# A change to a kernel

A Trainium2 kernel in raw Bass. Each change is traced through the code before it is run; then its result is given, and at the end why.

## The inputs

From the reference program:

~~~python
D_MODEL = 1024
BATCH = 1
SEQ = 512
DEPTH = 1
GRID_W = 64
HEAD_DIM = 64
N_HEADS_DIL = 8
N_HEADS_NA = 8
WIDTH_DIL = N_HEADS_DIL * HEAD_DIM
WIDTH_NA = N_HEADS_NA * HEAD_DIM
DIL_PATTERNS = ((128, 1), (512, 4), (2048, 16))
QUERY_BLOCK = 64
NA_ROWS_MAX = 8
NA_COLS = 16
T5_BUCKETS = 32
T5_MAX_DISTANCE = 1024
D_FF = 2816
CONV_WIDTH = 3
RMS_EPS = 1e-6
IN_SPLITS = (WIDTH_DIL, WIDTH_DIL, WIDTH_DIL, WIDTH_NA, WIDTH_NA, WIDTH_NA, D_MODEL, D_MODEL)
IN_COLS = sum(IN_SPLITS)
DEPTH_2 = 2
CTX_LEN = 256
N_BRANCH = 3
BRANCH_W = 1024
Q_BLOCK = 128
EPS = 1e-6
ROPE_BASE = 10000.0
NEG_INF = -1e30
MLA_HEADS = 8
MLA_NOPE = 64
MLA_ROPE = 32
MLA_V = 128
MLA_Q_RANK = 384
MLA_KV_RANK = 256
DIFF_HEADS = 8
DIFF_HD = 64
DIFF_V = 2 * DIFF_HD
SWA_HEADS = 16
SWA_KV_HEADS = 4
SWA_GROUP = SWA_HEADS // SWA_KV_HEADS
SWA_HD = 64
WINDOW = 128
D_IN = sum(IN_SPLITS_2)
_drawn_inputs = setup_inputs
def setup_inputs(seed=0):
    out = dict(first_inputs(seed))
    for name, value in second_inputs(seed + 1).items():
        if name != "x":
            out[name + "_2"] = value
    return out
def setup_inputs(seed=0):
    import zlib
    import numpy as np
    out = dict(_drawn_inputs(seed))
    spreads = {}
    factors = {'g_mix': 8.0,
     'g_ffn': 3.898,
     'conv_b': 8.0,
     'g_final': 2.714,
     'b_mod_2': 5.188,
     'norm_g_2': 5.635,
     'mla_q_norm_2': 8.0,
     'mla_kv_norm_2': 8.0,
     'diff_lq1_2': 2.911,
     'diff_lk1_2': 8.0,
     'diff_lk2_2': 6.283,
     'diff_subln_2': 8.0,
     'swa_sink_2': 8.0,
     'final_norm_2': 2.865}
    for name, (base, spread) in spreads.items():
        noise = np.random.default_rng([zlib.crc32(name.encode()), seed]).standard_normal(out[name].shape)
        drawn = base * np.exp(spread * noise) if base else spread * noise
        out[name] = __import__('jax').numpy.asarray(drawn.astype(out[name].dtype))
    for name, factor in factors.items():
        out[name] = (out[name] * factor).astype(out[name].dtype)
    return out
~~~

## The kernel

This version passes the check below. Parts that the changes do not touch are left out, as marked.

~~~python
import math
from contextlib import ExitStack
import numpy as np
import concourse.bass as bass
from concourse import mybir
F32 = mybir.dt.float32
F32R = mybir.dt.float32r
ACT = mybir.ActivationFunctionType
ALU = mybir.AluOpType
AXX = mybir.AxisListType.X
D = 1024
NK = D // 128
LAT = 512
# ... lines 14 to 17 left out
NEG = -1.0e30
# ... lines 19 to 23 left out
V_BADA, V_GMIX, V_C, V_C2, V_CC, V_BMOD = 0, 48, 56, 64, 72, 80
# ... lines 25 to 41 left out
    c["colmask"] = np.tile(np.where(ok, 0.0, NEG), (2, 1)).astype(np.float32)
# ... lines 43 to 52 left out
    c["cos_hd"] = np.tile(np.cos(ah), (4, 1)).astype(np.float32)
    c["sin_hd"] = np.tile(np.sin(ah), (4, 1)).astype(np.float32)
    am = angles(32)
    c["cos_mla"] = np.concatenate([np.ones((64, LAT)), np.tile(np.cos(am), (2, 1))]).astype(np.float32)
    c["sin_mla"] = np.concatenate([np.zeros((64, LAT)), np.tile(np.sin(am), (2, 1))]).astype(np.float32)
# ... lines 58 to 70 left out
class Stage:
    def __init__(self, kind, **kw):
        self.kind = kind
        self.p = kw
        self.base = {}
    def __getitem__(self, key):
        return self.p.get(key)
    def at(self, base):
        self.base = dict(base)
        return self
# ... lines 81 to 85 left out
def plan():
    st = [Stage("setup"), Stage("mod"), Stage("norm", what="h1", nk=8, size=D, ctx=False)]
    units = dict(n=4, nh=3, subs=1, cq=False, first=True, unroll=1)
# ... lines 89 to 94 left out
        ni, nc = (6, 8) if cq else (4, 6)
# ... lines 96 to 111 left out
    keys = ("h n square added square_mm rstd scaled high low_row lat_sq lat_ss lat_rs lat_ri lat_sp lat_n rinv spread fin down_ev x_t mm_ev rope_in rope_mm roped q_mm k_mm k_out q_out kv_ev kv_low vt_in vt_mm v_ev z_ev tanh scores maxed exped normed "
# ... lines 113 to 118 stand in the diff
        s.index = i
        k = s.kind
        if k == "norm":
# ... lines 122 to 175 left out
def program(nc, w, out, scratch_t5, scratch_na, rows_t5, rows_na):
    stages, totals = plan()
    ctx = ExitStack()
    with ctx:
        def sb(name, shape, dt=F32):
            return ctx.enter_context(nc.sbuf_tensor(name, shape, dt))
# ... lines 182 to 188 left out
        YM = sb("y_and_merged", [128, 24 * TOK])
# ... lines 190 to 206 left out
        PP = sb("probs", [128, 5120])
        PT = sb("probsT", [128, 2, LAT])
        VT = sb("vectors", [128, 356])
        ident = sb("ident", [128, 128])
        ones = sb("ones", [128, 128])
        TAB = {k: sb(k, list(w["const_" + k].shape)) for k in
               ("colmask", "cos_hd", "sin_hd", "cos_mla", "sin_mla", "rot_hd", "rot_mla")}
        MLAST = sb("mask_last", [128, 512])
        MOD = sb("mod", [128, 96, 2])
        MB = sb("mod_buffers", [128, 640])
        CS = MB[:, 0:512].rearrange("p (c k m) -> p c k m", c=2, k=NK)
        PICK = sb("pick", [128, 2])
        MP = MB[:, 512:640]
        AC = sb("norm_scale", [128, 6, NK])
        GS = sb("subln", [128, 2])
        NLAM = sb("neg_lambda", [128, 2])
        LT = sb("lambda_parts", [128, 4])
        SK = sb("sink", [128, 2, 16])
        NSK = sb("neg_sink", [128, 2, 16])
        REL = sb("rel_bias_and_one", [33, 8])
# ... lines 227 to 234 left out
        PS = ctx.enter_context(nc.psum_tensor("ps", [128, 4096], F32))
        def bank(b, n=512, lo=0):
            return PS[:, 512 * b + lo:512 * b + lo + n]
# ... lines 238 to 248 left out
        WMOD = YM[:, 0:16 * D].rearrange("p (s k m) -> p s k m", s=4, k=NK)
        VROW = PP[:, 2048:2432].rearrange("p (a d) -> p a d", a=3)
        RPB = MLAST[:, 384:512]
        T5V = PP[:, 2560:3584]
        OH = PP[:, 3584:4608]
        MPS = PP[:, 3584:4608].rearrange("p (s n) -> p s n", s=2)
        LAMV = PP[:, 4608:5120].rearrange("p (l a d) -> p l a d", l=2, a=4)
        def sem(name):
            return ctx.enter_context(nc.semaphore(name))
        S = {k: sem("s_" + k) for k in totals if k not in ("h", "n")}
        s_raw = [sem("s_raw0"), sem("s_raw1")]
        s_plain = [sem("s_plain0"), sem("s_plain1")]
        s_high = sem("s_whigh")
        s_low = sem("s_wlow")
        s_h = sem("s_split_done")
        s_n = sem("s_plain_done")
        s_load = sem("s_load")
# ... lines 266 to 271 stand in the diff
        s_vecs = sem("s_vecs")
        s_lam = sem("s_lam")
        s_vec = sem("s_vec")
        s_rpb = sem("s_rpb")
        s_t5 = sem("s_t5")
        s_na = sem("s_na")
        s_fence = {e: sem("s_fence_" + e) for e in ("pe", "act", "dve")}
        s_wmod = [sem(f"s_wmod{j}") for j in range(4)]
        s_mod = sem("s_mod")
        s_cs = sem("s_cs")
        s_out = sem("s_out")
        s_mask = sem("s_mask")
        s_ref = sem("s_ref")
        win1 = w["w_in"][0].rearrange("(k p) m -> p k m", p=128)
# ... lines 286 to 306 left out
        def load_split(sp, s, t, per, off, parts):
            if not isinstance(t, int) or s.base["h"] + t * per + off >= 2:
                sp.wait_ge(s_low, cnt(s, "h", t, per, off - 1))
            k = slot(s, "h", off) if not isinstance(t, int) else (s.base["h"] + t * per + off) % 2
            for dst, src in parts:
                sp.dma_start(WRAW[:, k, dst[0], dst[1]], src).then_inc(s_raw[k], 16)
        def cols(wv, c0, n=128, at=0):
            return [((slice(4 * a, 4 * a + 4), slice(at, at + n)), wv[:, 4 * a:4 * a + 4, bass.ds(c0, n)]) for a in (1, 0)]
# ... lines 315 to 323 left out
        def sp_setup(sp, s):
# ... lines 325 to 348 left out
            sp.wait_ge(s_rpb, 16)
            sp.dma_start(rows_na, RPB[0:120, :]).then_inc(s_rpb, 16)
        def act_tables(act):
            x = w["x"][0].rearrange("(a p) d -> p a d", p=128)
            for a in range(4):
                act.dma_start(XROWS[a], x[:, a, :]).then_inc(s_x, 16)
# ... lines 355 to 357 left out
            act.dma_start(RPB[0:120, 48:79], w["na_rpb"][0].rearrange("h a b -> (h a) b")).then_inc(s_rpb, 16)
            loads = []
# ... lines 360 to 371 stand in the diff
            sp.dma_start(WMOD[:, n], wada[:, :, 512 * g:512 * g + 512]).then_inc(s_wmod[n], 16)
        def sp_stage(sp, s):
            k, l = s.kind, s["l"]
            if k == "setup":
                sp_setup(sp, s)
            elif k == "units":
                n, nh = s["n"], s["nh"]
                name = s["name"]
# ... lines 380 to 393 stand in the diff
                                for e in (2 * j - 2, 2 * j - 1):
                                    load_plain(sp, s, i, s["nn"], e, pcols(wada, 8, 128 * (m0 + 4 * i + e)))
                        if name == "dil":
# ... lines 397 to 408 left out
                else:
                    def body(t, u, i):
                        load_split(sp, s, t, 2, 1, cols(win2[l], i * 128 + C_Z + 2048))
                        load_split(sp, s, t, 2, 2, cols(win2[l], i * 128 + (C_SQ + 128)))
                    load_split(sp, s, 0, 2, 0, cols(win2[l], C_SQ))
                    repeat(sp, 7, 1, body)
# ... lines 415 to 420 stand in the diff
                                load_split(sp, s, t, 4, 2 * j, cols(win1, i * 128 + (3072 + 1024 * j)))
                            load_split(sp, s, t, 4, 2 * j + 1, [((slice(2 * a, 2 * a + 2), slice(0, 128)), (wbd, wbn)[j][:, 2 * a:2 * a + 2, bass.ds(i * 128, 128)])
# ... lines 423 to 464 left out
        def dve_low(dve, s, t, per, off, nk=NK):
            k = raw_slot(s, t, per, off)
            g = s.base["h"] + off + (t * per if isinstance(t, int) else 2)
            if s["h_end"] is not None and isinstance(t, int) and g >= s["h_end"]:
                return
            dve.wait_ge(s_high, cnt(s, "h", t, per, off + 1))
            nc.vector.tensor_tensor(WL[:, k, 0:nk], WRAW[:, k, 0:nk], WR[:, k, 0:nk].bitcast(F32), ALU.subtract).then_inc(s_low, 1)
        def mm(*a, **kw):
            return nc.tensor.matmul(*a, **kw)
# ... lines 474 to 520 left out
        def mod_parts(dst, wt, c):
            for kc in range(NK):
                j = 32 * (kc % 4)
                last = mm(dst[j:j + 32, :], CS[:, c, kc, :], wt(kc), start=kc < 4, stop=kc >= 4, skip_group_check=True)
            return last
        def mod_total(pe, s, t, per, off, col):
            pe.wait_ge(S["mod_copy"], cnt(s, "mod_copy", t, per, off + 1))
            mm(col, MP[:, :], PICK[:, :], start=True, stop=True).then_inc(S["mod_sum"], 1)
        def mod_block(pe, s, t, per, off, c, b, at=0):
# ... lines 530 to 532 left out
        def act_mod(act, s, t, per, off, b, at=0):
# ... lines 534 to 663 left out
        def act_exps(act, s, t, u, i, sub, splits, after=lambda idx: None):
# ... lines 665 to 679 left out
        def dve_softmax(dve, s, t, u, i, sub, splits, after=lambda idx: None):
# ... lines 681 to 845 left out
        def evac_twin(eng, s, t, u, i, j, after=lambda c: None):
# ... lines 847 to 856 left out
        def evac_pt(eng, s, t, u, i, sub, which, after=None):
# ... lines 858 to 961 left out
        def pe_turn_v(pe, s, t, u):
            if s["name"] in ("mla", "swa"):
                return
            pe.wait_ge(S["vt_in"], cnt(s, "vt_in", t, s["unroll"], u + 1))
            for tt in range(4 if s["first"] else 6):
                last = nc.tensor.transpose(PS[:, 128 * tt:128 * tt + 128], v_features(s)[:, 128 * tt:128 * tt + 128], ident[:, :])
            last.then_inc(S["vt_mm"], 1)
        def pe_proj_z(pe, s, t, u, i):
            name, ui = s["name"], s["unroll"]
            if s["first"]:
                return
            if name == "mla":
                pe.wait_ge(S["roped"], cnt(s, "roped", t, ui, u + 1))
                pe_split(pe, s, t, 2, u, 128, tgroups(2, s["cq"]))
            elif name == "diff":
                pe_split(pe, s, t, 4, 3, 128, tgroups(2, s["cq"]))
# ... lines 978 to 982 left out
        def act_proj_qk(act, s, t, u, i, first=False):
# ... lines 984 to 1052 left out
        def dve_proj_qk(dve, s, t, u, i, first=False):
# ... lines 1054 to 1073 left out
        def act_proj_v(act, s, t, u, i, first=False):
            if s["name"] in ("mla", "swa"):
                return
            if first and not s["first"]:
                act_high(act, s, t, s["nh"], 3)
            act.wait_ge(s_h, cnt(s, "h", t, s["nh"], 3))
            for d, p in evac_cols(s, 0, v_features(s), not s["first"]):
                last = act.activation(d, p, ACT.Copy)
            last.then_inc(S["vt_in"], 1)
            if s["first"]:
                act_high(act, s, t, s["nh"], 3)
        def dve_proj_v(dve, s, t, u, i, first=False):
# ... lines 1086 to 1112 left out
        def dve_proj_z(dve, s, t, u, i):
            if s["first"]:
                return
            per, off = z_off(s, u)
            if s["name"] != "swa":
                dve_low(dve, s, t, per, off + 1)
            dve.wait_ge(S["tanh"], cnt(s, "tanh", t, s["unroll"], u + 1))
            for d, p in evac_cols(s, 2, Z, s["cq"]):
                last = nc.vector.scalar_tensor_tensor(out=d, in0=d, scalar=1.0, in1=p, op0=ALU.add, op1=ALU.mult)
            last.then_inc(S["z_ev"], 1)
            nc.vector.drain()
# ... lines 1124 to 1171 left out
        def pe_oss(pe, s, t, u, i):
            pe.wait_ge(S["o_sq"], cnt(s, "o_sq", t, s["unroll"], u + 1))
            groups = [(0, LAT, 5)] + ([(LAT, CTX, 7)] if s["cq"] else [])
            for lo, n, b in groups:
# ... lines 1176 to 1189 stand in the diff
            for key, per in (("h", s["nh"]), ("n", s["nn"]), ("v_ev", 1), ("vt_in", 1), ("vt_mm", 1), ("z_ev", 1), ("q_out", 1), ("q_mm", 1), ("rope_in", 1), ("tanh", 1), ("kv_ev", 1), ("kv_low", 1),
# ... lines 1191 to 1193 left out
        def splits(s, nxt, t, u, sub):
            name = s["name"]
            if name == "mla":
                return []
            if name == "swa":
                return [(0, (s, t, 2, 2))]
            return [(0, (nxt, t, s["nh"], 1)), (side_plan(s)[1], (nxt, t, s["nh"], 2))]
        def pe_units(pe, s):
            name = s["name"]
            nxt = moved(s)
            def prologue():
                for _ in qk_steps(pe, s, 0, 0, 0, False):
                    pass
                pe_rope(pe, s, 0, 0, name)
                for _ in v_steps(pe, s, 0, 0, 0):
                    pass
                if name == "diff":
                    pe_proj_z(pe, s, 0, 0, 0)
                pe_turn_v(pe, s, 0, 0)
# ... lines 1213 to 1237 left out
            def late_mods(i, blocks):
                for e in blocks:
                    k = s["nn"] * i + e
                    if e >= s["nn"]:
# ... lines 1242 to 1247 stand in the diff
            def wait_q(t, u):
                pe.wait_ge(S["qk_low"], cnt(s, "qk_low", t, s["unroll"], u + 1))
            def step(t, u, i):
# ... lines 1251 to 1262 left out
                if name == "mla":
                    pe_scores(pe, s, t, u, i, 0, mla_side(t, u, i), nz + n_side)
                    pe_values(pe, s, t, u, i, 0, lambda: pe_rope(pe, nxt, t, u, name))
# ... lines 1266 to 1273 stand in the diff
                    pe_twin_values(pe, s, t, u, i, side=late_mods(i, (1, 2)))
                else:
                    pe_values(pe, s, t, u, i, 0, lambda: pe_rope(pe, nxt, t, u, name), values, 3)
                for _ in values:
                    pass
# ... lines 1279 to 1286 stand in the diff
            def epilogue(t, u, i):
# ... lines 1288 to 1307 left out
            if name == "swa":
# ... lines 1309 to 1311 left out
                epilogue(7, 0, 7)
            else:
# ... lines 1314 to 1319 stand in the diff
            else:
                for j in range(2):
                    for hf in range(2):
                        off = scratch_na.offset + (2 * i + j) * 64 * 1920 + (1 - hf) * 128 + 63
                        src = bass.AP(tensor=scratch_na.tensor, offset=off, ap=[[1919, 64], [128, 14], [1, 64]])
                        act.dma_start(BT[64 * hf:64 * hf + 64, j, :].rearrange("p (a c) -> p a c", c=64), src).then_inc(S["bias"], 16)
        def act_units(act, s):
            name = s["name"]
            nxt = moved(s)
            def mla_z(t, u, i, idx):
                if idx == z_group(s):
                    act_proj_z(act, s, t, u, i)
            def swa_z(t, u, i, idx):
                if idx == 2 * z_group(s) + 1:
# ... lines 1334 to 1346 stand in the diff
                    act_proj_z(act, s, 0, 0, 0)
# ... lines 1348 to 1352 left out
            def step(t, u, i):
                def mid(idx):
                    if name == "swa":
                        swa_z(t, u, i, idx)
                    if name == "mla":
# ... lines 1358 to 1371 stand in the diff
                else:
# ... lines 1373 to 1379 left out
                    evac_pt(act, s, t, u, i, 0, 0, between)
# ... lines 1381 to 1392 stand in the diff
                    act_proj_z(act, s, t, u, i)
# ... lines 1394 to 1421 left out
                    nc.vector.tensor_tensor(bt, bt, TAB["colmask"][:, :].unsqueeze(1).to_broadcast([128, 14, 64]), ALU.add)
                nc.vector.drain()
        def dve_units(dve, s):
            name = s["name"]
            nxt = moved(s)
            def mla_z(t, u, i, idx):
                if idx == z_group(s):
                    dve_proj_z(dve, s, t, u, i)
            def swa_z(t, u, i, idx):
# ... lines 1431 to 1433 left out
            def prologue():
                dve_proj_qk(dve, s, 0, 0, 0, True)
                dve_qk_low(dve, s, 0, 0, 0)
                dve_proj_v(dve, s, 0, 0, 0, True)
# ... lines 1438 to 1454 stand in the diff
                    return
# ... lines 1456 to 1459 left out
                if name == "diff":
# ... lines 1461 to 1469 stand in the diff
                if name == "mla":
                    dve_proj_z(dve, s, t, u, i)
# ... lines 1472 to 1522 left out
                act.dma_start(SQ_ROWS[:, a, :], c[:, a, :]).then_inc(S["ctx_in"], 16)
        def tiles_of(ctx):
            return 6 if ctx else 4
        def norm_bank(s):
            return 3 if s["what"] == "h1" else 6 if s["what"] in ("h2", "final") or s["l"] == 1 else 0
        def done_in_out(s):
            return norm_bank(s) == 6
        def squares(kc, lo, n):
            return RS[:, lo:lo + n] if kc == 0 else SQ[:, kc % 2, lo:lo + n]
        def dve_add(dve, s, kc, ctx):
            dve.wait_ge(S["square"], s.base["square"] + kc + 1)
            n = TOK if ctx else LAT
            nc.vector.tensor_tensor(RS[:, 0:n], RS[:, 0:n], squares(kc, 0, n), ALU.add).then_inc(S["added"], 1)
            nc.vector.drain()
        def warm_root(act):
            act.activation(RT[:, 6:7], EPSB[:, :], ACT.Sqrt)
# ... lines 1539 to 1545 left out
        def pe_sums(pe, s):
            pe.wait_ge(S["added"], s.base["added"] + NK - 1)
            for tt in range(tiles_of(s["ctx"])):
                last = mm(bank(norm_bank(s), 2, 2 * tt), RS[:, 128 * tt:128 * tt + 128], ones[:, 0:2], start=True, stop=True, skip_group_check=True)
            last.then_inc(S["square_mm"], 1)
# ... lines 1551 to 1595 left out
        def dve_inverse(dve, s):
            dve.wait_ge(S["rstd"], s.base["rstd"] + 1)
            nt = tiles_of(s["ctx"])
            nc.vector.reciprocal(RT[:, 0:nt], RT[:, 0:nt]).then_inc(S["rinv"], 1)
        def dve_scaled(dve, s, kc):
            split = s["what"] in ("h1", "h2", "layer")
            at = norm_spread(s)
            for x, lo, n, a, b in norm_source(s, kc):
                dst = scaled_row(s, kc)[:, lo:lo + n] if split else x
                last = nc.vector.scalar_tensor_tensor(out=dst, in0=x, scalar=a, in1=bank(at if lo == 0 else at + 1, n), op0=ALU.mult, op1=ALU.mult)
            if s["what"] == "gfinal":
                last.then_inc(S["fin"], 1)
            if split:
                last.then_inc(S["scaled"], 1)
        def dve_low_row(dve, s, kc):
            dve.wait_ge(S["high"], s.base["high"] + kc + 1)
            for x, lo, n, a, b in norm_source(s, kc):
                last = nc.vector.scalar_tensor_tensor(out=HL[:, kc, lo:lo + n], in0=scaled_row(s, kc)[:, lo:lo + n], scalar=b,
                                                      in1=HR[:, kc, lo:lo + n].bitcast(F32), op0=ALU.add, op1=ALU.subtract)
            last.then_inc(S["low_row"], 1)
            nc.vector.drain()
# ... lines 1617 to 1666 left out
        def dve_latent_inverse(dve, s, g):
            nt = latent_tiles(s, g)
            dve.wait_ge(S["lat_rs"], s.base["lat_rs"] + g + 1)
            nc.vector.reciprocal(LT2[:, g, 0:nt], LT2[:, g, 0:nt]).then_inc(S["lat_ri"], 1)
        def dve_latent(dve, s, g):
            v = nc.vector
            dve.wait_ge(S["lat_sp"], s.base["lat_sp"] + g + 1)
            for kc in LROWS[g]:
                at = (V_QN + 3 * s["l"] + kc) if g == 0 else (V_KVN + 2 * s["l"] + kc - 3)
# ... lines 1676 to 1679 left out
            v.drain()
# ... lines 1681 to 1727 stand in the diff
# ... lines 1728 to 1778 left out
            elif k == "down":
                for b in range(22):
# ... lines 1781 to 1789 left out
                    for m in range(4):
                        for a in range(2):
                            fh, fl = f_rows(kb, a)
                            trio = [(WR[:, k, 4 * a + m], fh), (WR[:, k, 4 * a + m], fl), (WL[:, k, 4 * a + m], fh)]
                            for e, (x, y) in enumerate(trio):
                                last = mm(bank(4 * hf + m), x, y, start=kb == 0 and a == 0 and e == 0, stop=kb == 10 and a == 1 and e == 2,
# ... lines 1796 to 1801 stand in the diff
# ... lines 1802 to 1807 left out
                pe.wait_ge(S["mm_ev"], s.base["mm_ev"] + 8 + 6)
                mm(bank(2)[0:96, :], TAB["rot_mla"][:, :], Q[0:96, 0:LAT], start=True, stop=True).then_inc(S["rope_mm"], 1)
# ... lines 1810 to 1825 left out
            elif k == "store":
                for kc in range(8):
                    a, hf = kc // 2, kc % 2
# ... lines 1829 to 1833 left out
        def act_stage(act, s):
            k, l = s.kind, s["l"]
# ... lines 1836 to 1862 stand in the diff
                act_rounded(act, first, 1)
# ... lines 1864 to 1875 stand in the diff
                act_units(act, s)
            elif k == "merge":
# ... lines 1878 to 1881 left out
                def y_round(kc):
                    act.activation(YT[kc % 4][:, 0:nn], Y[:, kc, 0:nn], ACT.Copy).then_inc(S["y_round"], 1)
# ... lines 1884 to 1981 left out
        def modulation(v, m0, m1, ps, bias):
            v.tensor_tensor(MOD[:, m0:m1, :], ps.rearrange("p (m c) -> p m c", c=2),
                            VT[:, bias:bias + m1 - m0].unsqueeze(2).to_broadcast([128, m1 - m0, 2]), ALU.add)
        def norm_scale(v, a, m0, c, g):
            v.scalar_tensor_tensor(out=AC[:, a, :], in0=MOD[:, m0:m0 + 8, c], scalar=1.0, in1=VT[:, g:g + 8], op0=ALU.add, op1=ALU.mult)
        def dve_stage(dve, s):
            k, l = s.kind, s["l"]
            v = nc.vector
            if k == "setup":
                v.memset(RPB[:, :], 0.0).then_inc(s_zero, 1)
                v.memset(REL[32:33, :], 1.0).then_inc(s_zero, 1)
# ... lines 1993 to 2017 stand in the diff
                        v.tensor_tensor(LAMV[:, ll, 2 * j, :], LAMV[:, ll, 2 * j, :], LAMV[:, ll, 2 * j + 1, :], ALU.mult)
                v.drain()
# ... lines 2020 to 2022 left out
                v.drain().then_inc(s_lam, 1)
# ... lines 2024 to 2027 left out
                dve.wait_ge(s_ref, 1)
                for ll in range(2):
                    li = 0.8 - 0.6 * math.exp(-0.3 * ll)
# ... lines 2031 to 2058 stand in the diff
                dve_units(dve, s)
# ... lines 2060 to 2164 left out
            elif k == "down":
# ... lines 2166 to 2180 left out
                for hf in range(2):
                    dve.wait_ge(s_h, s.base["h"] + 21 + hf)
                    for m in range(4):
                        kc = 4 * hf + m
                        v.scalar_tensor_tensor(out=XT[:, kc, :], in0=bank(kc), scalar=MOD[:, 40 + kc, 0:1], in1=XT[:, kc, :],
                                               op0=ALU.mult, op1=ALU.add).then_inc(S["down_ev"], 1)
                    if hf == 0:
                        v.drain()
# ... lines 2189 to 2194 stand in the diff
                    dve.wait_ge(s_h, s.base["h"] + j + 1)
# ... lines 2196 to 2199 left out
                    last.then_inc(S["mm_ev"], 1)
# ... lines 2201 to 2204 left out
                v.drain()
# ... lines 2206 to 2221 left out
                        v.tensor_copy(PP[:, TOK * (j - 2):TOK * (j - 1)], PS[:, b:b + TOK]).then_inc(S["mm_ev"], 1)
# ... lines 2223 to 2229 left out
            elif k == "store":
                for kc in range(8):
                    a, hf = kc // 2, kc % 2
                    dve.wait_ge(S["x_t"], s.base["x_t"] + 8 + kc + 1)
                    v.tensor_copy(YM[:, 1024 * a + 512 * hf:1024 * a + 512 * hf + 512], bank(kc)).then_inc(s_out, 1)
# ... lines 2235 to 2241 left out
        def f_rows(kb, a):
            if kb == 0:
                return (QH, KH)[a][:, 0:LAT], (QL, KL)[a][:, 0:LAT]
# ... lines 2245 to 2251 stand in the diff
            if me == "pe" and (s["what"] == "gfinal" or s.kind == "up"):
# ... lines 2253 to 2258 left out
        def _(sp):
# ... lines 2260 to 2264 left out
                sp.dma_start(o[:, a, :], YM[:, 1024 * a:1024 * a + 1024]).then_inc(s_load, 16)
# ... lines 2266 to 2272 stand in the diff
            for s in stages:
# ... lines 2274 to 2302 left out
    scratch_t5 = nc.dram_tensor("scratch_t5", (8, 128, 1024), _mybir.dt.float32).ap()
    scratch_na = nc.dram_tensor("scratch_na", (8, 64, 1920), _mybir.dt.float32).ap()
    rows_t5 = nc.dram_tensor("rows_t5", (8, 1024), _mybir.dt.float32).ap()
    rows_na = nc.dram_tensor("rows_na", (120, 128), _mybir.dt.float32).ap()
# ... lines 2307 to 2309 left out
~~~

## The check

Each version is built for the chip and then run in the instruction-level simulator with its race detector on. The run must end, and the outputs must be finite and agree with the reference within bounds. A version can fail by a data race, a semaphore race, a deadlock, NaN or inf, wrong values, a read of memory that it has not written, or a refusal by the build. The simulator fills memory that was never written with NaN and refuses most reads of bytes that still belong to an earlier tile.

## Change 1, to the kernel above

~~~diff
--- before.py
+++ after.py
@@ -113,6 +113,8 @@
             "pt_act pt_dve rl_mm transposed o_done o_sq o_ss o_rs y bias merged up_ev gelu f_high f_low y_low y_high y_round m_high m_low out_ev ctx_in mod_copy mod_sum qk_high qk_low").split()
     for k in keys:
         now[k] = 0
+    dil, na = st[3], st[4]
+    dil.p["follower"], na.p["leader"] = na, dil
     now["y"] = 1
     for i, s in enumerate(st):
         s.base = dict(now)
@@ -266,6 +268,8 @@
         s_ident = sem("s_ident")
         s_x = sem("s_x")
         s_rel = sem("s_rel")
+        s_rotary = sem("s_rotary")
+        s_spread = [sem(f"s_spread{j}") for j in range(4)]
         s_zero = sem("s_zero")
         s_setup = sem("s_setup")
         s_t5v = sem("s_t5v")
@@ -360,12 +364,13 @@
             for k in range(4):
                 loads += [(LAMV[:, :, k, :], w["diff_" + ("lq1", "lk1", "lq2", "lk2")[k] + "_2"].unsqueeze(0).to_broadcast([128, 2, 64]))]
             loads += [(SK[:, :, :], w["swa_sink_2"].unsqueeze(0).to_broadcast([128, 2, 16]))]
-            loads += [(TAB[k][:, :], w["const_" + k]) for k in TAB]
+            loads += [(TAB["colmask"][:, :], w["const_colmask"])]
             for dst, src in loads:
                 act.dma_start(dst, src).then_inc(s_load, 16)
             assert len(loads) * 16 == sum_loads
         sum_vec = (6 + 6 + 5) * 16
-        sum_loads = (4 + 1 + len(TAB)) * 16
+        sum_loads = (4 + 1 + 1) * 16
+        ROTARY = ("cos_hd", "sin_hd", "cos_mla", "sin_mla", "rot_hd", "rot_mla")
         MOD_ORDER = (0, 2, 1, 3)
         def load_mod(sp, n):
             g = MOD_ORDER[n]
@@ -380,14 +385,16 @@
                 if s["first"]:
                     c0 = 0 if name == "dil" else 1536
                     m0 = 16 if name == "dil" else 32
-                    for j in range(0 if name == "dil" else 1, 3):
+                    for j in range(3 if name == "dil" else 0):
                         load_split(sp, s, 0, 3, j, cols(win1, c0 + 512 * j))
                     for i in range(4):
-                        if i == 3:
+                        if i == 3 and name == "na":
                             load_split(sp, s, 0, 3, 12, cols(win1, c0 + 1536))
                         for j in range(3):
                             if i < 3:
                                 load_split(sp, s, i + 1, 3, j, cols(win1, c0 + 512 * j + 128 * (i + 1)))
+                            elif name == "dil":
+                                load_split(sp, s["follower"], 0, 3, j, cols(win1, 1536 + 512 * j))
                             if name == "dil" and i == 0 and j == 1:
                                 sp.wait_ge(s_mod, 4)
                             if j > 0:
@@ -415,6 +422,8 @@
                     load_split(sp, s, 7, 2, 1, cols(win2[l], 7 * 128 + C_Z + 2048))
             elif k == "merge":
                 if s["subs"] == 2:
+                    for name in ROTARY:
+                        sp.dma_start(TAB[name][:, :], w["const_" + name]).then_inc(s_rotary, 16)
                     def body(t, u, i):
                         for j in range(2):
                             if not (isinstance(i, int) and i + j == 0):
@@ -1176,14 +1185,22 @@
                 last = mm(bank(b - 1, n), ones[:, :], EB[:, 0, lo:lo + n], start=True, stop=True)
             last.then_inc(S["o_ss"], 1)
         def units(eng, s, prologue, step, epilogue):
-            prologue()
+            if s["leader"] is None:
+                prologue()
             n = s["n"] - 1
             if s["first"]:
                 for i in range(n):
                     step(i, 0, i)
             else:
                 repeat(eng, n, s["unroll"], step)
-            epilogue(n // s["unroll"], n % s["unroll"], n)
+            if s["follower"] is not None:
+                step(n, 0, n)
+            else:
+                epilogue(n // s["unroll"], n % s["unroll"], n)
+        def ahead_of(s, moved_on, t, u, i):
+            if s["follower"] is not None and isinstance(i, int) and i == s["n"] - 1:
+                return s["follower"], 0, 0, 0
+            return moved_on, t, u, i + 1
         def moved(s):
             m = Stage(s.kind, **s.p)
             m.base = dict(s.base)
@@ -1242,6 +1259,8 @@
                         continue
                     if k:
                         mod_flush(k - 1)
+                    elif s["leader"] is not None:
+                        mod_total(pe, s["leader"], 0, 0, 19, bank(1, 2, 70))
                     mod_block(pe, s, i, s["nn"], e, 0 if e < 4 else 1, 1, 384)
                     yield
                     yield
@@ -1266,8 +1285,9 @@
                     for _ in v_steps(pe, nxt, t, u, i + 1):
                         pass
                     return
-                pe_scores(pe, s, t, u, i, 0, qk_steps(pe, nxt, t, u, i + 1, True), n_side)
-                values = v_steps(pe, nxt, t, u, i + 1)
+                nx, nt, nu, ni = ahead_of(s, nxt, t, u, i)
+                pe_scores(pe, s, t, u, i, 0, qk_steps(pe, nx, nt, nu, ni, True), n_side)
+                values = v_steps(pe, nx, nt, nu, ni)
                 if s["first"]:
                     for _ in late_mods(i, (0,)):
                         pass
@@ -1279,8 +1299,8 @@
                 if s["first"]:
                     for _ in late_mods(i, (3,)):
                         pass
-                pe_proj_z(pe, nxt, t, u, i + 1)
-                pe_turn_v(pe, nxt, t, u)
+                pe_proj_z(pe, nx, nt, nu, ni)
+                pe_turn_v(pe, nx, nt, nu)
                 if s["first"]:
                     for _ in late_mods(i, (4,)):
                         pass
@@ -1314,6 +1334,7 @@
                 units(pe, s, prologue, step, epilogue)
         def load_bias(act, s, i):
             if s["name"] == "dil":
+                act.wait_ge(s_spread[i], 16)
                 src = bass.AP(tensor=scratch_t5.tensor, offset=scratch_t5.offset + 2 * i * 131072 + 128,
                               ap=[[1023, 128], [131072, 2], [1, 896]])
                 act.dma_start(BT[:, :, :], src).then_inc(S["bias"], 16)
@@ -1334,13 +1355,11 @@
                     act_proj_z(act, s, t, u, i)
                     act_high(act, nxt, t, 2, 1)
             def prologue():
+                act_proj_qk(act, s, 0, 0, 0, True)
                 if s["first"]:
-                    act.wait_ge(*((s_t5, 32) if s["name"] == "dil" else (s_na, 16)))
                     load_bias(act, s, 0)
-                    if s["name"] == "dil":
-                        act.wait_ge(s_rpb, 32)
-                        act.dma_start(scratch_na, rows_na.rearrange("(h a) j -> h (a j)", h=8).unsqueeze(1).to_broadcast([8, 64, 1920])).then_inc(s_na, 16)
-                act_proj_qk(act, s, 0, 0, 0, True)
+                    act.wait_ge(s_rpb, 32)
+                    act.dma_start(scratch_na, rows_na.rearrange("(h a) j -> h (a j)", h=8).unsqueeze(1).to_broadcast([8, 64, 1920])).then_inc(s_na, 16)
                 act_qk_high(act, s, 0, 0, 0)
                 act_proj_v(act, s, 0, 0, 0, True)
                 if name not in ("mla", "swa"):
@@ -1358,14 +1377,19 @@
                         mla_z(t, u, i, idx)
                     if name == "diff" and idx == side_plan(s)[1] - 1:
                         act_q_out(act, nxt, t, u)
-                act_exps(act, s, t, u, i, 0, splits(s, nxt, t, u, 0), mid)
+                nx, nt, nu, ni = ahead_of(s, nxt, t, u, i)
+                act_exps(act, s, t, u, i, 0, splits(s, nx, nt, nu, 0), mid)
                 if s["first"]:
-                    load_bias(act, s, i + 1)
+                    if nx is s["follower"]:
+                        act.wait_ge(s_na, 16)
+                        load_bias(act, nx, 0)
+                    else:
+                        load_bias(act, s, i + 1)
                 if name == "swa":
                     act_proj_qk(act, nxt, t, u, i + 1)
                     evac_twin(act, s, t, u, i, 0, lambda c: act_qk_high(act, nxt, t, u, i + 1) if c == 3 else None)
                     return
-                act_proj_qk(act, nxt, t, u, i + 1)
+                act_proj_qk(act, nx, nt, nu, ni)
                 if s["first"]:
                     act_mod(act, s, i, s["nn"], 0, 1, 384)
                     evac_twin(act, s, t, u, i, 0, beside(i))
@@ -1381,12 +1405,12 @@
                 if name == "diff":
                     act_osq(act, s, t, u, i)
                 else:
-                    act_proj_v(act, nxt, t, u, i + 1)
+                    act_proj_v(act, nx, nt, nu, ni)
                 if s["first"]:
                     for e in range(3, s["nn"]):
                         act_mod(act, s, i, s["nn"], e, 1, 384)
                 if name != "mla":
-                    act_proj_z(act, nxt, t, u, i + 1)
+                    act_proj_z(act, nx, nt, nu, ni)
             def epilogue(t, u, i):
                 act_exps(act, s, t, u, i, 0, splits(s, nxt, t, u, 0) if name == "swa" else [])
                 if name == "mla":
@@ -1438,17 +1462,18 @@
                 if name not in ("mla", "swa"):
                     dve_proj_z(dve, s, 0, 0, 0)
             def step(t, u, i):
+                nx, nt, nu, ni = ahead_of(s, nxt, t, u, i)
                 def beside(c):
                     if c == 1:
-                        dve_proj_qk(dve, nxt, t, u, i + 1)
+                        dve_proj_qk(dve, nx, nt, nu, ni)
                         if s["first"]:
-                            dve_qk_low(dve, nxt, t, u, i + 1)
+                            dve_qk_low(dve, nx, nt, nu, ni)
                     if c == 3 and name == "diff":
                         dve_low(dve, nxt, t, 4, 3)
                     if c == (4 if name == "swa" else 5) and not s["first"]:
                         dve_qk_low(dve, nxt, t, u, i + 1)
                 dve_bias(dve, s, i)
-                dve_softmax(dve, s, t, u, i, 0, splits(s, nxt, t, u, 0), (lambda idx: (swa_z if name == "swa" else mla_z)(t, u, i, idx)) if name in ("mla", "swa") else lambda idx: None)
+                dve_softmax(dve, s, t, u, i, 0, splits(s, nx, nt, nu, 0), (lambda idx: (swa_z if name == "swa" else mla_z)(t, u, i, idx)) if name in ("mla", "swa") else lambda idx: None)
                 if name == "swa":
                     evac_twin(dve, s, t, u, i, 1, beside)
                     dve_output(dve, s, t, u, i, 0)
@@ -1461,9 +1486,9 @@
                     dve_proj_v(dve, nxt, t, u, i + 1)
                 dve_output(dve, s, t, u, i, 0)
                 if name != "diff":
-                    dve_proj_v(dve, nxt, t, u, i + 1)
+                    dve_proj_v(dve, nx, nt, nu, ni)
                 if name != "mla":
-                    dve_proj_z(dve, nxt, t, u, i + 1)
+                    dve_proj_z(dve, nx, nt, nu, ni)
             def epilogue(t, u, i):
                 dve_bias(dve, s, i)
                 dve_softmax(dve, s, t, u, i, 0, splits(s, nxt, t, u, 0) if name == "swa" else [])
@@ -1681,47 +1706,52 @@
         def pe_stage(pe, s):
             k, l = s.kind, s["l"]
             if k == "setup":
-                first = stages[2]
-                pe.wait_ge(s_ident, 16)
-                pe.wait_ge(s_x, 64)
-                for kc in range(NK):
+                vectors, first = stages[1], stages[2]
+                def turn_x(kc):
                     if kc >= 4:
                         pe.wait_ge(S["mm_ev"], kc - 3)
                     for a in range(4):
                         last = nc.tensor.transpose(bank(4 + kc % 4, 128, 128 * a), XROWS[a][:, 128 * kc:128 * kc + 128], ident[:, :])
                     last.then_inc(S["x_t"], 1)
+                def parts_of(n):
+                    pe.wait_ge(s_wmod[n], 16)
+                    mod_parts(bank(4 + n), lambda kc: WMOD[:, n, kc, :], 0).then_inc(s_mod, 1)
+                def totals_of(n):
+                    pe.wait_ge(S["mod_copy"], vectors.base["mod_copy"] + n + 1)
+                    for e in range(4):
+                        m = 4 * MOD_ORDER[n] + e
+                        last = mm(bank(3, 2, 64 + 2 * m), MPS[:, n % 2, 128 * e:128 * e + 128], PICK[:, :], start=True, stop=True)
+                    last.then_inc(S["mod_sum"], 1)
+                pe.wait_ge(s_ident, 16)
+                pe.wait_ge(s_x, 64)
+                for kc in range(4):
+                    turn_x(kc)
                 pe.wait_ge(s_vec, sum_vec)
                 for j, n in ((0, 128), (1, 128), (2, 100)):
                     last = nc.tensor.transpose(PS[:, 128 * j:128 * j + n], VROW[0:n, j, :], ident[0:n, 0:n])
                 last.then_inc(s_setup, 1)
+                for kc in range(4, NK):
+                    turn_x(kc)
+                pe.wait_ge(s_cs, 2)
+                pe.wait_ge(S["mm_ev"], NK)
+                parts_of(0)
                 pe_sums(pe, first)
                 pe.wait_ge(s_rel, 32)
                 pe.wait_ge(s_zero, 2)
                 for hf in range(2):
-                    last = mm(PS[0:8, 512 * (1 + hf):512 * (2 + hf)], REL[:, :], OH[0:33, 512 * hf:512 * hf + 512], start=True, stop=True)
+                    last = mm(PS[0:8, 1024 * hf:1024 * hf + 512], REL[:, :], OH[0:33, 512 * hf:512 * hf + 512], start=True, stop=True)
                 last.then_inc(s_t5v, 1)
-            elif k == "mod":
-                first = stages[2]
-                def parts_of(n):
-                    pe.wait_ge(s_wmod[n], 16)
-                    mod_parts(bank(4 + n), lambda kc: WMOD[:, n, kc, :], 0).then_inc(s_mod, 1)
-                def totals_of(n):
-                    pe.wait_ge(S["mod_copy"], s.base["mod_copy"] + n + 1)
-                    for e in range(4):
-                        m = 4 * MOD_ORDER[n] + e
-                        last = mm(bank(3, 2, 64 + 2 * m), MPS[:, n % 2, 128 * e:128 * e + 128], PICK[:, :], start=True, stop=True)
-                    last.then_inc(S["mod_sum"], 1)
-                pe.wait_ge(s_cs, 2)
-                parts_of(0)
+                parts_of(1)
+                totals_of(0)
                 pe.wait_ge(S["rinv"], first.base["rinv"] + 1)
                 pe_spread(norm_spread(first), RT, False).then_inc(S["spread"], 1)
-                parts_of(1)
-                totals_of(0)
                 totals_of(1)
                 parts_of(2)
                 parts_of(3)
                 totals_of(2)
                 totals_of(3)
+            elif k == "mod":
+                pass
             elif k == "norm":
                 pe_norm(pe, s)
             elif k == "units":
@@ -1796,6 +1826,8 @@
                                           skip_group_check=True)
                     last.then_inc(s_h, 1)
             elif k == "pre":
+                if l == 0:
+                    pe.wait_ge(s_rotary, 16 * len(ROTARY))
                 pe_rows_two(pe, s, 0, (tgroups(0, s["cq"]), tgroups(2, s["cq"])), "low_row")
                 for j in range(2, 6):
                     pe.wait_ge(S["mm_ev"], s.base["mm_ev"] + 8 + j - 1)
@@ -1836,27 +1868,30 @@
             if k == "setup":
                 first = stages[2]
                 act_tables(act)
-                for kc in range(NK):
+                def square(kc):
                     act.wait_ge(S["mm_ev"], kc + 1)
                     if kc >= 3:
                         act.wait_ge(S["added"], first.base["added"] + kc - 2)
                     act_row(act, first, kc)
+                def copy(n):
+                    act.wait_ge(s_mod, n + 1)
+                    act.activation(MPS[:, n % 2, :], bank(4 + n), ACT.Copy).then_inc(S["mod_copy"], 1)
+                def spread_pair(j):
+                    act.dma_start(scratch_t5[2 * j:2 * j + 2], rows_t5[2 * j:2 * j + 2].unsqueeze(1).to_broadcast([2, 128, 1024])).then_inc(s_spread[j], 16)
+                for kc in range(3):
+                    square(kc)
                 act.wait_ge(s_vecs, 1)
                 act.wait_ge(s_zero, 3)
                 act.activation(CS[:, 0, :, 0], VT[:, V_C:V_C + 8], ACT.Tanh, scale=0.5)
                 act.activation(CS[:, 1, :, 0], VT[:, V_C2:V_C2 + 8], ACT.Tanh, scale=0.5)
                 act.activation(CS[:, 1, :, 1], VT[:, V_CC:V_CC + 8], ACT.Tanh, scale=0.5).then_inc(s_cs, 1)
-                act.wait_ge(s_lam, 1)
-                act.activation(LT[:, :], LT[:, :], ACT.Exp).then_inc(s_ref, 1)
+                for kc in range(3, NK):
+                    square(kc)
+                warm_root(act)
+                copy(0)
                 act_root(act, first)
                 act.wait_ge(s_t5v, 2)
                 act.dma_start(rows_t5, T5V[0:8, :]).then_inc(s_t5, 16)
-            elif k == "mod":
-                first = stages[2]
-                def copy(n):
-                    act.wait_ge(s_mod, n + 1)
-                    act.activation(MPS[:, n % 2, :], bank(4 + n), ACT.Copy).then_inc(S["mod_copy"], 1)
-                copy(0)
                 copy(1)
                 act_rounded(act, first, 0)
                 copy(2)
@@ -1864,12 +1899,18 @@
                 act_rounded(act, first, 2)
                 copy(3)
                 act.wait_ge(s_t5, 16)
-                act.dma_start(scratch_t5, rows_t5.unsqueeze(1).to_broadcast([8, 128, 1024])).then_inc(s_t5, 16)
+                spread_pair(0)
                 act_rounded(act, first, 3)
                 for j in range(2):
                     act_high(act, Stage("first", h_end=None).at(first.base), 0, 0, j)
                 for kc in range(4, NK):
                     act_rounded(act, first, kc)
+                for j in range(1, 4):
+                    spread_pair(j)
+                act.wait_ge(s_lam, 1)
+                act.activation(LT[:, :], LT[:, :], ACT.Exp).then_inc(s_ref, 1)
+            elif k == "mod":
+                pass
             elif k == "norm":
                 act_norm(act, s)
             elif k == "units":
@@ -1993,25 +2034,52 @@
                 v.memset(EPSB[:, :], EPS)
                 v.memset(ones[:, :], 1.0)
                 v.memset(CS[:, :, :, :], 0.0).then_inc(s_zero, 1)
-                first = stages[2]
-                for kc in range(NK):
+                vectors, first = stages[1], stages[2]
+                def copy_x(kc):
                     dve.wait_ge(S["x_t"], kc + 1)
                     v.tensor_copy(XT[:, kc, :], bank(4 + kc % 4)).then_inc(S["mm_ev"], 1)
-                    if kc >= 2:
-                        dve_add(dve, first, kc - 1, False)
-                dve_add(dve, first, NK - 1, False)
-                v.drain().then_inc(S["y"], 1)
+                def vectors_of(hf):
+                    dve.wait_ge(S["mod_sum"], vectors.base["mod_sum"] + 2 * hf + 2)
+                    for m in (4 * hf, 8 + 4 * hf):
+                        modulation(v, m, m + 4, bank(3, 8, 64 + 2 * m), V_BADA + m)
+                    v.drain()
+                    v.scalar_tensor_tensor(out=AC[:, 0, 4 * hf:4 * hf + 4], in0=MOD[:, 8 + 4 * hf:12 + 4 * hf, 0], scalar=1.0,
+                                           in1=VT[:, V_GMIX + 4 * hf:V_GMIX + 4 * hf + 4], op0=ALU.add, op1=ALU.mult)
+                    v.drain()
+                for kc in range(4):
+                    copy_x(kc)
                 dve.wait_ge(s_setup, 1)
                 v.tensor_copy(VT[:, :], PS[:, 0:356]).then_inc(s_vecs, 1)
+                dve_add(dve, first, 1, False)
+                dve_add(dve, first, 2, False)
+                copy_x(4)
                 dve.wait_ge(s_cs, 1)
                 for a, b, vv in ((0, 0, V_C), (1, 0, V_C2), (1, 1, V_CC)):
                     v.scalar_tensor_tensor(out=CS[:, a, :, b], in0=CS[:, a, :, b], scalar=1.0, in1=VT[:, vv:vv + 8], op0=ALU.add, op1=ALU.mult)
                 v.drain()
                 v.tensor_scalar(CS[:, :, :, :], CS[:, :, :, :], 0.5, None, ALU.mult)
                 v.drain().then_inc(s_cs, 1)
+                for kc in range(5, NK):
+                    copy_x(kc)
+                for kc in range(3, NK):
+                    dve_add(dve, first, kc, False)
+                v.tensor_reduce(PICK[:, :], ident[:, :].rearrange("p (j m) -> p m j", j=4)[:, 0:2, :], AXX, ALU.add)
+                v.drain().then_inc(S["y"], 1)
+                dve_inverse(dve, first)
                 dve.wait_ge(s_t5v, 1)
-                v.tensor_copy(T5V[0:8, :], PS[0:8, 512:1536]).then_inc(s_t5v, 1)
-                v.tensor_reduce(PICK[:, :], ident[:, :].rearrange("p (j m) -> p m j", j=4)[:, 0:2, :], AXX, ALU.add)
+                v.tensor_copy(T5V[0:8, 0:512], PS[0:8, 0:512])
+                v.tensor_copy(T5V[0:8, 512:1024], PS[0:8, 1024:1536]).then_inc(s_t5v, 1)
+                vectors_of(0)
+                dve.wait_ge(S["spread"], first.base["spread"] + 1)
+                for kc in range(NK):
+                    if kc == 4:
+                        vectors_of(1)
+                    dve_scaled(dve, first, kc)
+                    if kc:
+                        dve_low_row(dve, first, kc - 1)
+                    if kc in (4, 5):
+                        dve_low(dve, Stage("first", h_end=None).at(first.base), 0, 0, kc - 4)
+                dve_low_row(dve, first, NK - 1)
                 dve.wait_ge(s_load, sum_loads)
                 for ll in range(2):
                     for j in range(2):
@@ -2031,28 +2099,8 @@
                     v.tensor_tensor(NLAM[:, ll:ll + 1], LT[:, 2 * ll + 1:2 * ll + 2], LT[:, 2 * ll:2 * ll + 1], ALU.subtract)
                     v.drain()
                     v.tensor_scalar(NLAM[:, ll:ll + 1], NLAM[:, ll:ll + 1], -li, None, ALU.add)
-                dve_inverse(dve, first)
             elif k == "mod":
-                first = stages[2]
-                def vectors(hf):
-                    dve.wait_ge(S["mod_sum"], s.base["mod_sum"] + 2 * hf + 2)
-                    for m in (4 * hf, 8 + 4 * hf):
-                        modulation(v, m, m + 4, bank(3, 8, 64 + 2 * m), V_BADA + m)
-                    v.drain()
-                    v.scalar_tensor_tensor(out=AC[:, 0, 4 * hf:4 * hf + 4], in0=MOD[:, 8 + 4 * hf:12 + 4 * hf, 0], scalar=1.0,
-                                           in1=VT[:, V_GMIX + 4 * hf:V_GMIX + 4 * hf + 4], op0=ALU.add, op1=ALU.mult)
-                    v.drain()
-                vectors(0)
-                dve.wait_ge(S["spread"], first.base["spread"] + 1)
-                for kc in range(NK):
-                    if kc == 4:
-                        vectors(1)
-                    dve_scaled(dve, first, kc)
-                    if kc:
-                        dve_low_row(dve, first, kc - 1)
-                    if kc in (4, 5):
-                        dve_low(dve, Stage("first", h_end=None).at(first.base), 0, 0, kc - 4)
-                dve_low_row(dve, first, NK - 1)
+                pass
             elif k == "norm":
                 dve_norm(dve, s)
             elif k == "units":
@@ -2189,6 +2237,8 @@
                         for kc in range(1, 4):
                             dve_add(dve, s, kc, False)
             elif k == "pre":
+                if l == 0:
+                    dve.wait_ge(s_rotary, 16 * len(ROTARY))
                 for j in range(6):
                     if j:
                         dve_low(dve, s, 0, 0, j + 1)
@@ -2245,7 +2295,9 @@
             return f_high(kb)[:, a], f_low(kb)[:, a]
         def fence(eng, me, s):
             eng.drain().then_inc(s_fence[me], 1)
-            if me == "pe" and (s.kind in ("pre", "units", "mod") or s.kind == "norm" and s["what"] in ("h1", "h2", "layer")):
+            if s["follower"] is not None:
+                return
+            if me == "pe" and (s.kind in ("pre", "units", "setup", "mod") or s.kind == "norm" and s["what"] in ("h1", "h2", "layer")):
                 return
             if me == "act" and (s.kind == "down" or s["what"] == "gfinal"):
                 return
@@ -2266,7 +2318,7 @@
             sp.wait_ge(s_load, sum_loads + 64)
             sp.wait_ge(s_vec, sum_vec)
             sp.wait_ge(s_rpb, 32)
-            sp.wait_ge(s_t5, 32)
+            sp.wait_ge(s_t5, 16)
             sp.wait_ge(s_na, 16)
         @block.tensor
         def _(pe):
~~~

### Trace

1. The hunks in order.
- plan: `dil.p["follower"], na.p["leader"] = na, dil` links stages 3 and 4.
- Semaphores: `s_rotary` and `s_spread[0..3]` are new.
- act_tables: only `colmask` stays in `loads`; `sum_loads` becomes (4+1+1)*16 = 96.
- sp_stage: the dil stage now loads na's weights 0–2 on `s_raw`; the merge stage loads the six rotary tables on `s_rotary`.
- units and `ahead_of`: the dil epilogue becomes a step that feeds na's first trip; PE, ACT and DVE take `nx, nt, nu, ni`.
- late_mods: adds a `mod_total` into bank 1 column 70.
- load_bias: waits `s_spread[i]`. The ACT prologue is reordered.
- pe_stage: the mod work moves into setup. The T5 matmuls go to banks 0 and 2, and the totals still go to bank 3.
- act_stage: `copy(0)`, which writes `MPS`, moves before `act_root` and before the `s_t5v` wait. The broadcast is split into four.
- dve_stage: mod is merged into setup and T5V is copied in two pieces.
- pre: PE and DVE wait 96 on `s_rotary`. fence returns early for the leader; the final `s_t5` wait is 16.

2. Load counts. `loads` holds 4 LAMV entries, 1 SK and 1 colmask, six DMAs, 96 increments against `sum_loads` 96. The rotary loads are 6 × 16 = 96, and `pre` waits `16 * len(ROTARY)` = 96. Both counts match.

3. Does `s_spread[i]` cover what load_bias reads? dil reads heads 2i and 2i+1, from `scratch_t5.offset + 2 * i * 131072`. `spread_pair(j)` writes `scratch_t5[2 * j:2 * j + 2]` and increments `s_spread[j]` by 16, after `act.wait_ge(s_t5, 16)`. Indices 0 to 3 all exist. The Trainium skill's DMA page says that only the full 16 means all the data has landed, and the wait is for 16. The na branch is preceded by `act.wait_ge(s_na, 16)` in the step that issues its first load.

4. Can setup's row loop deadlock? PE turns x 0–3, then transposes the vectors. DVE copies 0–3, takes `s_setup`, raises `s_vecs`, then adds 1 and 2, which need squares 2 and 3. ACT supplies squares 0–2 before it waits for `s_vecs`. PE turn 4 needs mm_ev 1, which is already there; turn 7 needs mm_ev 4. Square 3 needs added 1, and square 7 needs added 5, from the add of row 5, which itself needs square 5 only. The loop advances to mm_ev 8 and added 7.

5. Bank 0 is reused by `PS[0:8, 1024 * hf:...]` for hf 0. Its old content, `PS[:, 0:356]`, is read by DVE before `s_vecs`. DVE later brings `s_cs` to 2, and PE waits `s_cs` 2 before this matmul. That read is therefore ordered before the overwrite.

6. Which bytes does the moved `copy(0)` write? `act.activation(MPS[:, n % 2, :], bank(4 + n), ACT.Copy)` with n = 0 writes slot 0 of `MPS = PP[:, 3584:4608].rearrange("p (s n) -> p s n", s=2)`, that is PP columns 3584 to 4095 on 128 partitions. The line above it reads `OH = PP[:, 3584:4608]`. The one-hot table and the mod parts share these columns.

7. Who still reads `OH`? The PE matmuls `mm(PS[0:8, 1024 * hf:1024 * hf + 512], REL[:, :], OH[0:33, 512 * hf:512 * hf + 512], ...)`. With hf 0 the moving operand is PP[0:33, 3584:4096], exactly within the bytes of `copy(0)`. With hf 1 it is 4096 to 4607, slot 1, written by `copy(1)`.

8. Is the read ordered before the write? Before the change, ACT ran `act.wait_ge(s_t5v, 2)` and issued the rows_t5 DMA in setup, and `copy(0)` came in the mod stage after it. `s_t5v` reaches 1 only when the last T5 matmul completes, so both halves of OH were finished. Now ACT runs squares 3–7, `warm_root`, `copy(0)`, `act_root`, and only then `act.wait_ge(s_t5v, 2)`. The sole wait inside `copy(0)` is `s_mod` ≥ 1.

9. Where is `s_mod` raised? `parts_of(0)` raises it in PE order before `pe_sums(pe, first)`, before `pe.wait_ge(s_rel, 32)`, and before the T5 matmuls. So `s_mod` = 1 says nothing about the OH reads. ACT's earlier waits concern x rows, adds, vectors and zeroing; none follows the T5 matmuls. On PE, the waits ahead of those matmuls are `added` 7, `s_rel` 32 and `s_zero` 2; none follows `copy(0)`. Neither direction is ordered: ACT's write and PE's read of PP[0:33, 3584:4096] race.

10. Could timing hide it? After square 7, ACT has only the warm-up activation before `copy(0)`. PE must wait for DVE's add of row 7, then run its sums, before reading OH. The likely run has the write first, so the relative-bias rows would also be wrong numbers. The unordered pair is there whichever comes first.

11. `copy(1)` sits after `s_t5v` 2, so slot 1 is ordered after the OH reads. The exposure is slot 0 only.

12. A second question: bank 3. `pe_sums` puts its sums at `bank(norm_bank(s), 2, 2 * tt)`, bank 3 for h1, columns 0 to 7, and `act_root` follows on ACT; its body is left out, though `square_mm` feeds the root. `totals_of(0)` writes bank 3 at columns 64 and up and waits only `mod_copy` 1, which ACT raises before `act_root`. Previously the `rinv` wait stood ahead of `totals_of(0)`; now it stands behind it. Assuming the root reads its sums from bank 3, PE may write that bank while ACT reads it. The Trainium skill's PSUM page calls that a collision per bank and quadrant even at disjoint columns.

13. The follower path: na's prologue is skipped, and dil's last step passes `(follower, 0, 0, 0)` to projections, v and z on all three engines, and the follower to splits on ACT and DVE. SP loads follower weights 0–2 at i = 3. The bodies of these helpers and of `cnt` are largely left out, so no finding is rested on them.

14. Weighing. The OH overwrite is fixed by printed lines alone, sits in setup and precedes every attention stage; the bank 3 overlap is of the same kind and slightly later. Wrong bias values would follow from the former, but the race detector meets the unordered access first. The forecast is a data race on PP[0:33, 3584:4096] between ACT's `copy(0)` and PE's T5 matmul.

Verdict before the run: it fails with a data race (chance of passing: 4 in 100).

### Result

The version failed with a data race.

~~~text
RaceCondition: Single-core race (core 0)
WRITE(probs) without proper synchronization with prior op READ(probs) which is PE instruction #48, but this WRITE is only synchronized with PE instructions through #43.
Prior Instruction I-1530 :  PE Matmult wait:S[s_zero]>=2 out=[dt.float32@ps_set:[[4096, 8], [1, 512]]] in=[dt.float32@probs_set+3584:[[5120, 33], [1, 512]], dt.float32@rel_bias_and_one_set:[[8, 33], [1, 8]]] start_tensor_calc=True stop_tensor_calc=True tile_size=(64, 32) tile_position=(0, 0) 
Current Instruction I-14235 : ACT Activation wait:S[s_mod]>=1 out=[dt.float32@probs_set+3584:[[5120, 128], [1, 512]]] in=[dt.float32@ps_set+2048:[[4096, 128], [1, 512]], 0, 1, 0] func=ActivationFunctionType.Copy  update:S[s_mod_copy]++1
~~~

## Trying a fix

Steps 6 to 9 found it: I-14235 is `copy(0)` writing `MPS` slot 0, and I-1530 is PE's T5 read of `OH`, instruction #48 against synchronization through #43. Placing `copy(0)` after `s_t5v` 2 also orders step 12's root and DVE's `PICK` write before `totals_of(0)`.

~~~diff
--- before.py
+++ after.py
@@ -1889,8 +1889,8 @@
                     square(kc)
                 warm_root(act)
-                copy(0)
                 act_root(act, first)
                 act.wait_ge(s_t5v, 2)
                 act.dma_start(rows_t5, T5V[0:8, :]).then_inc(s_t5, 16)
+                copy(0)
                 copy(1)
                 act_rounded(act, first, 0)
~~~

The T5 matmuls need nothing from `copy(0)`, and DVE reaches `s_t5v` 2 before it waits for `mod_sum`, so the new place closes no cycle. The order `mod_copy` 0 to 3 and every count stay. The `PICK` read is now behind DVE's reduction. The remaining risk is a second fault in the untested dil-to-na handover, the moved rotary loads or the dropped fences, whose bodies are partly left out. Chance of passing: 72 in 100.

The patched version passed the check.

The pass confirms that the reported race is gone. It does not separate the effects on bank 3 and `PICK`, neither of which a message reported, and the patched version was not run on a chip. What the try says of the root rests on a left-out body. The patch cures the fault but takes back the early place of `copy(0)`, ahead of the root and of the `s_t5v` wait. Likely also enough: `s_t5v` 1 before `copy(0)`, with `totals_of(0)` behind the `rinv` wait again.

## Why change 1 failed

The rule, from the architecture page of the Trainium skill, is that engines are ordered only through semaphores, so a write needs such a path from an earlier read on another engine. Before the change, `copy(0)` ran in the mod stage, behind ACT's wait for `s_t5v` 2. A chip would be exposed too: no wait tied the moved write to the read, so it could replace the one-hot table first.

The trace in hindsight. The forecast was right; steps 6 to 9 decided it.

Step 9 is false in "the waits ahead of those matmuls are `added` 7, `s_rel` 32 and `s_zero` 2": PE also waits for `s_ident`, `s_x`, `s_vec`, `s_cs` 2, `mm_ev` and `s_wmod[0]`, though none follows `copy(0)`. Step 10's "The likely run has the write first" was a guess; the message names the READ as prior.

Step 4's "need squares 2 and 3" gives counts; in the row numbers that the step uses elsewhere, adds 1 and 2 need squares 1 and 2. Step 12 assumed what the left-out body of `act_root` reads, and step 13 rested no finding on its left-out bodies. Step 12's bank 3 overlap was never reported. In the patched version `act_root` comes before `copy(0)` on ACT, so `mod_copy` 1 follows it.

The trace missed `PICK`: in the failing version `totals_of(0)` no longer follows the `rinv` wait, so nothing printed orders it after the `tensor_reduce`. In the patched version DVE raises `s_t5v` to 2 after that reduction, and `copy(0)` waits for it.

To carry over. When a write to one view of a shared buffer moves ahead of a wait, list every other view of those columns and check that the remaining waits order the write after every earlier read and write through them. For each operand of a matmul moved ahead of a wait, check that the remaining waits follow the write that fills it.
